# A change to a kernel

A Trainium2 kernel in raw Bass. Each change is traced through the code before it is run; then its result is given, and at the end why.

## The inputs

From the reference program:

~~~python
D_MODEL = 1024
BATCH = 1
SEQ = 512
DEPTH = 2
A_HEADS = 4
A_DK = 128
A_DV = 128
A_KD = A_HEADS * A_DK
A_WIDTH = A_HEADS * A_DV
A_CHUNK = 64
B_Q_HEADS = 8
B_KV_HEADS = 2
B_HEAD_DIM = 64
B_WIDTH = B_Q_HEADS * B_HEAD_DIM
B_KV_WIDTH = B_KV_HEADS * B_HEAD_DIM
WINDOW = 128
ROPE_DIM = B_HEAD_DIM // 4
ROPE_THETA = 500000.0
AB_IN_WIDTH = 2 * A_KD + 2 * A_WIDTH + B_WIDTH + 2 * B_KV_WIDTH
AB_OUT_WIDTH = A_WIDTH + B_WIDTH
POOL_WINDOWS = (2, 4, 8, 16)
POOL_GROUPS = 4
POOL_GROUP = D_MODEL // POOL_GROUPS
D_FF = 2816
CONV_WIDTH = 3
N_EVEN = (DEPTH + 1) // 2
N_ODD = DEPTH // 2
ALPHA = (2.0 * DEPTH) ** 0.25
BETA = (8.0 * DEPTH) ** -0.25
LN_EPS = 1e-5
RMS_EPS = 1e-6
F32 = jnp.float32
CTX_LEN = 256
GRID_W = 64
N_EVEN_2 = (DEPTH + 1) // 2
N_ODD_2 = DEPTH // 2
N_MOD = 6
EPS = 1e-6
MIX_WIDTH = D_MODEL
FOURIER_WIDTH = MIX_WIDTH // 2
FOURIER_GROUPS = 4
FOURIER_GROUP_DIM = FOURIER_WIDTH // FOURIER_GROUPS
GLA_HEADS = 4
GLA_DV = GLA_VAL_WIDTH // GLA_HEADS
def setup_inputs(seed=0):
    out = dict(first_inputs(seed))
    for name, value in second_inputs(seed + 1).items():
        if name != "x":
            out[name + "_2"] = value
    return out
def setup_inputs(seed=0):
    import zlib
    import numpy as np
    out = dict(_drawn_inputs(seed))
    spreads = {}
    factors = {'hgrn_norm_g': 8.0,
     'attn_sinks': 8.0,
     'pool_scale': 8.0,
     'ffn_conv_b': 8.0,
     'g_norm_mix_2': 3.739,
     'g_norm_ffn_2': 3.175,
     'g_norm_final_2': 2.723,
     'g_gla_out_2': 7.183,
     'g_q_2': 8.0,
     'g_k_2': 8.0,
     'b_ffn_conv_2': 3.739}
    for name, (base, spread) in spreads.items():
        noise = np.random.default_rng([zlib.crc32(name.encode()), seed]).standard_normal(out[name].shape)
        drawn = base * np.exp(spread * noise) if base else spread * noise
        out[name] = __import__('jax').numpy.asarray(drawn.astype(out[name].dtype))
    for name, factor in factors.items():
        out[name] = (out[name] * factor).astype(out[name].dtype)
    return out
~~~

## The kernel

This version passes the check below. Parts that the changes do not touch are left out, as marked.

~~~python
from contextlib import ExitStack, contextmanager
import numpy as np
import concourse.bass as bass
from concourse import mybir
F32 = mybir.dt.float32
F32R = mybir.dt.float32r
I32 = mybir.dt.int32
U8 = mybir.dt.uint8
ALU = mybir.AluOpType
ACT = mybir.ActivationFunctionType
AX = mybir.AxisListType
P = 128
D = 1024
KD = D // P
CTX, LAT = 256, 512
TALL = CTX + LAT
CHUNK = 128
# ... lines 18 to 21 left out
NMOD = 6 * KD
JW = 192
JOBS = 6 * D // JW
START_JOBS = -(-2 * D // JW)
# ... lines 26 to 37 left out
class Ticket:
    def __init__(self, counter, value, loop):
        self.counter, self.value, self.loop = counter, value, loop
class Counter:
    def __init__(self, name, sem):
        self.name, self.sem, self.value = name, sem, 0
# ... lines 44 to 46 left out
class Program:
# ... lines 48 to 53 left out
    def wait(self, engine, *tickets):
        due = []
        for t in tickets:
            if t is None:
                continue
            value = t.value
            if t.loop is not None and t.loop.closed:
                value += (t.loop.count - 1) * t.loop.strides.get(t.counter.name, 0)
            inside = t.loop is not None and not t.loop.closed
            key = (engine, t.counter.name, inside)
            if self.waited.get(key, -1) >= value:
                continue
            self.waited[key] = value
            if inside:
                value = self.engines[engine].snap(value + t.loop.index * t.loop.strides.get(t.counter.name, 0))
            due.append((t.counter.sem, value))
        for sem, value in due:
            self.engines[engine].wait_ge(sem, value)
    def previous(self, t):
        return Ticket(t.counter, t.value - t.loop.strides[t.counter.name], t.loop)
    def done(self, name, instruction, step=1):
        c = self.counters[name]
        instruction.then_inc(c.sem, step)
        c.value += step
        return Ticket(c, c.value, self.loop)
    def at(self, name):
        return Ticket(self.counters[name], self.counters[name].value, self.loop)
    def pe(self, instruction):
        return self.done("pe", instruction)
    def act(self, instruction):
        return self.done("act", instruction)
    def dve(self, instruction):
        return self.done("dve", instruction)
    def pool(self, instruction):
        return self.done("pool", instruction)
    @contextmanager
    def repeat(self, count, **strides):
        start = {k: c.value for k, c in self.counters.items()}
        self.waited = {}
        with self.nc.Fori(0, count) as i:
            loop = self.loop = Loop(i, count, strides)
            yield i
        made = {k: c.value - start[k] for k, c in self.counters.items() if c.value != start[k]}
        assert made == strides, f"a pass of this loop adds {made}"
        loop.closed, self.loop, self.waited = True, None, {}
        for k, n in strides.items():
            self.counters[k].value += (count - 1) * n
class Kernel:
    def __init__(self, nc, ctx, ins, out):
        self.nc, self.ins, self.out = nc, ins, out
        self.p = Program(nc, ctx)
# ... lines 105 to 110 stand in the diff
        self.free_hl = [None, None]
        self.free_ps = [[], []]
        sb = lambda name, shape, dt=F32: ctx.enter_context(nc.sbuf_tensor(name, shape, dt))
        self.x = sb("x", [P, KD, TALL])
        self.h_hi = sb("h_hi", [P, KD, TALL], F32R)
        self.h_lo = sb("h_lo", [P, KD, TALL], F32R)
        self.w_raw = [sb(f"w_raw{i}", [P, FG * P]) for i in range(2)]
        self.w_hi = [sb(f"w_hi{i}", [P, FG * P], F32R) for i in range(2)]
        self.w_lo = [sb(f"w_lo{i}", [P, FG * P], F32R) for i in range(2)]
        self.ones = sb("ones", [P, P])
        self.ident = sb("ident", [P, P])
        self.mods1 = sb("mods1", [P, 2, NMOD])
        self.mods2 = sb("mods2", [P, 2, NMOD, 2])
        self.small = sb("small", [P, SMALL_COLS])
        self.mean = sb("mean", [P, LAT])
        self.rstd = sb("rstd", [P, TALL])
        self.coef = sb("coef", [P, 4, 2, KD])
        self.c_act = sb("c_act", [P, 3 * KD])
        self.rows = nc.dram_tensor("mod_rows", (4, 2, 6 * D), F32, kind="Internal").ap()
        self.modulations_done = []
        self.columns_read = None
        self.tmp = [sb(f"tmp{i}", [P, LAT]) for i in range(2)]
        self.ps = ctx.enter_context(nc.psum_tensor("ps", [P, 8, BANK], F32))
        self.x_done = self.h_done = self.coef_read = self.bank_free = self.mods_made = self.rstd_free = None
        self.h_plain = [None] * KD
        self.x_tile, self.tmp_free = [None] * KD, [[], []]
    def col(self, name, i=0, n=1):
        at = SMALL[name][0] + i
        return self.small[:, at:at + n]
    def fetch_tile(self, s, name, n, kt):
# ... lines 141 to 147 left out
    def split_tile(self, s, kt):
        p, nc = self.p, self.nc
        raw, hi, lo = (t[s][:, 0:kt * P] for t in (self.w_raw, self.w_hi, self.w_lo))
        p.wait("act", self.loaded[s], self.free_hl[s])
        high = p.act(nc.scalar.activation(hi, raw, ACT.Copy))
        p.wait("dve", high)
        self.low[s] = self.free_w[s] = p.dve(nc.vector.tensor_tensor(lo, raw, hi.bitcast(F32), ALU.subtract))
# ... lines 155 to 190 left out
    both = [(0, CTX, 0), (CTX, LAT, 1)]
    return both if tokens == TALL else both[1:]
class Stream:
    def __init__(self, k, name, first, count, hi, lo, tokens, ready=None):
        self.k, self.name, self.first, self.count, self.kt = k, name, first, count, ORDER[k.tile][2]
        self.hi, self.lo, self.tokens = hi, lo, tokens
        self.ready = list(k.h_ready[:self.kt]) if ready is None else ready
        self.kept = {}
        self.jobs = self.made = None
        assert ORDER[k.tile][:2] == (name, first) and ORDER[k.tile + count - 1][:2] == (name, first + count - 1)
    def host(self, jobs):
        self.jobs = jobs
        jobs.start(self.k.tile % 2)
        return self
    def hosted(self, n, back):
        return not isinstance(n, int) or 0 <= n - back < self.jobs.count
    def product(self, s, low, ps):
        k, p, nc = self.k, self.k.p, self.k.nc
        p.wait("pe", low, *k.free_ps[s])
        wh = k.w_hi[s][:, 0:self.kt * P].rearrange("p (k n) -> p k n", n=P)
        wl = k.w_lo[s][:, 0:self.kt * P].rearrange("p (k n) -> p k n", n=P)
        for c in range(self.kt):
            if self.ready:
                p.wait("pe", self.ready[c])
            for n, (a, b) in enumerate(((wh, self.hi), (wh, self.lo), (wl, self.hi))):
# ... lines 216 to 223 left out
    def step(self, n, s, consume):
        k = self.k
        ps = k.ps[:, 2 * s:2 * s + 2, :]
        product = self.product(s, k.low[s], ps)
# ... lines 228 to 236 left out
        if self.jobs is not None:
            if self.hosted(n, 2):
                self.jobs.store(n - 2, s)
            if self.hosted(n, 1):
                self.jobs.reduce(1 - s)
        k.add_sums()
        if self.made is not None:
            self.take(n - 1, 1 - s, consume)
        if self.jobs is not None and self.hosted(n, 0):
            self.jobs.compute(n, s)
        self.made = product
    def take(self, n, s, consume):
        self.k.free_ps[s] = list(consume(n, s, self.k.ps[:, 2 * s:2 * s + 2, :], self.made))
    def run(self, consume, **strides):
# ... lines 251 to 253 left out
        if self.jobs is not None:
            nv = len(self.jobs.vectors)
# ... lines 256 to 265 left out
        if self.jobs is not None:
            passes = min(passes, (self.jobs.count - peeled) // 2)
        if passes < 2:
            tiles(range(count))
        else:
            tiles(range(peeled))
            with p.repeat(passes, **total) as i:
                carry = lambda t: t and Ticket(t.counter, t.value, p.loop)
# ... lines 274 to 276 left out
                k.low = [carry(t) for t in k.low]
                k.loaded = [carry(t) for t in k.loaded]
                self.kept = {name: carry(t) for name, t in self.kept.items()}
                self.made = carry(self.made)
                if self.jobs is not None:
                    self.jobs.kept = {name: carry(t) for name, t in self.jobs.kept.items()}
                    self.jobs.made = carry(self.jobs.made)
# ... lines 284 to 288 left out
        if self.jobs is not None:
            for n in range(count, self.jobs.count + 2):
                slot = (s0 + n) % 2
                self.jobs.store(n - 2, slot)
                if self.hosted(n, 1):
                    self.jobs.reduce(1 - slot)
            k.modulations_done = self.jobs.read_all()
class Sums:
    def __init__(self, k, tokens, square):
        self.k, self.tokens, self.square, self.count = k, tokens, square, 0
    def add(self, f, written):
        k, p, nc = self.k, self.k.p, self.k.nc
        first, stop = self.count == 0, self.count == KD - 1
        if first:
            p.wait("pe", k.ones_set, k.bank_free, k.columns_read)
        self.count += 1
        for t0, tn, bank in segments(self.tokens):
            value = k.x[:, f, t0:t0 + tn]
            i = k.next_tmp()
            if self.square:
                p.wait("act", written, *k.tmp_free[i])
                squared = p.act(nc.scalar.activation(k.tmp[i][:, 0:tn], value, ACT.Square))
                p.wait("pe", squared)
                value = k.tmp[i][:, 0:tn]
            else:
                p.wait("pe", written)
            self.done = p.pe(nc.tensor.matmul(k.ps[:, 6 + (bank if self.tokens == TALL else 0), 0:tn], k.ones[:, :],
                                              value, start=first, stop=stop))
            if self.square:
                k.tmp_free[i] = [self.done]
# ... lines 319 to 326 left out
class Modulations:
    def __init__(self, space, block, layer, first, count, vectors):
# ... lines 329 to 331 left out
        self.raw, self.part, self.term, self.made = space.raw, space.part, space.term, None
        self.acc, self.row = ([t[:, 0:nv, :] for t in ts] for ts in (space.acc, space.row))
        self.kept = {"stored0": k.p.at("r0"), "stored1": k.p.at("r1")}
        self.after = list(k.modulations_done)
    def fetch(self, j, s, *after):
# ... lines 337 to 344 left out
        self.kept[f"loaded{s}"] = p.done(f"m{s}", k.nc.sync.dma_start(
# ... lines 346 to 349 left out
    def compute(self, j, s):
        k, p, nc = self.k, self.k.p, self.k.nc
        static = isinstance(j, int)
        ready = [self.kept[f"loaded{s}"], self.kept.get(f"reduced{s}"), k.c_done if static else None]
        c = lambda v, kk: k.c_act[:, v * KD + kk:v * KD + kk + 1]
        made = [None] * len(self.vectors)
# ... lines 356 to 370 left out
        parts, made = made[-1], [None] * len(self.vectors)
# ... lines 372 to 384 left out
        self.made = made[-1]
        if not static or j + 2 < self.count:
            self.fetch(j + 2, s, self.made)
    def reduce(self, s):
        k, p, nc = self.k, self.k.p, self.k.nc
        p.wait("pe", self.made, self.kept.get(f"taken{s}"), k.ones_set)
# ... lines 391 to 393 left out
        self.kept[f"reduced{s}"] = p.pe(last)
    def store(self, j, s):
        k, p, nc = self.k, self.k.p, self.k.nc
        p.wait("act", self.kept[f"reduced{s}"], self.kept[f"stored{s}"])
        n = len(self.vectors) * JW
        row = self.row[s][:, :, :].rearrange("p v n -> p (v n)")
        read = self.kept[f"taken{s}"] = p.act(nc.scalar.activation(row, k.ps[0:1, 4 + s, 0:n], ACT.Copy))
# ... lines 401 to 407 left out
        self.kept[f"stored{s}"] = p.done(
            f"r{s}", nc.sync.dma_start(out.unsqueeze(0), self.row[s][:, :, :]), 16)
        self.stores = [self.kept["stored0"], self.kept["stored1"]]
    def read_all(self):
        return [self.made, *self.stores]
class Stages(Kernel):
# ... lines 414 to 421 left out
    def condition_start(self):
# ... lines 423 to 425 left out
        with ExitStack() as ctx:
            jobs = Modulations(Space(self, ctx, "start"), 0, 0, 0, START_JOBS, [0])
            jobs.start(0)
            for n in range(jobs.count):
                jobs.compute(n, n % 2)
                jobs.reduce(n % 2)
                jobs.store(n, n % 2)
            self.modulations_done = jobs.read_all()
        self.columns_of(0, 0, [0], 0, 2 * KD)
    def rotary_table(self, i):
# ... lines 436 to 442 left out
        p.wait("dve", self.angles, self.rstd_free, *self.tmp_free[i])
        made = p.dve(nc.vector.tensor_scalar(turns, ang, float(1.0 / TWO_PI), quarter, ALU.mult, ALU.add))
        p.wait("dve", made)
        made = p.dve(nc.vector.tensor_scalar(turns, turns, 12582912.0, -12582912.0, ALU.add, ALU.add))
# ... lines 447 to 452 left out
        made = p.dve(nc.vector.tensor_scalar(dst, dst, quarter * TWO_PI, 3.1415925, ALU.add, ALU.min))
# ... lines 454 to 457 left out
    def columns_of(self, block, layer, vectors, f0, f1):
        p, nc = self.p, self.nc
        n, nv = f1 - f0, len(vectors)
        mods = self.mods1 if block == 0 else self.mods2
        turn = self.rstd[0:NMOD, 0:2 * P].rearrange("f (v c) -> f v c", v=2)
        rows = self.rows[block * 2 + layer, :, :].rearrange("v (f c) -> v f c", c=P)
        for v in range(nv):
            p.wait("sp", *self.modulations_done, self.rstd_free)
            loaded = p.done("turn", nc.sync.dma_start(turn[0:n, v, :], rows[ROW_OF[vectors[v]], f0:f1, :]), 16)
        p.wait("pe", loaded, self.columns_read)
        for v in range(nv):
            last = nc.tensor.matmul(self.ps[:, 7, v * n:(v + 1) * n], turn[0:n, v, :], self.ident[0:n, 0:n],
                                    is_transpose=True, start=True, stop=True)
        self.rstd_free = turned = p.pe(last)
        p.wait("dve", turned, self.consts)
        bias = self.col("ada_b" if block == 0 else "mod_b", layer * NMOD + f0, n)
        for v in range(nv):
            out = mods[:, layer, f0:f1] if block == 0 else mods[:, layer, f0:f1, SEG_OF[vectors[v]]]
            made = p.dve(nc.vector.tensor_tensor(out, self.ps[:, 7, v * n:(v + 1) * n], bias, ALU.add))
        self.columns_read = self.mods_made = made
        p.wait("dve", made)
        for m in (KD, 4 * KD):
            if f0 <= m < f1:
                for v in range(nv):
                    out = mods[:, layer, m:m + KD] if block == 0 else mods[:, layer, m:m + KD, SEG_OF[vectors[v]]]
                    self.mods_made = p.dve(nc.vector.tensor_scalar(out, out, 1.0, None, ALU.add))
    def mod(self, block, layer, m, f, seg=1):
        at = m * KD + f if isinstance(f, int) else f + m * KD
        at = slice(at, at + 1) if isinstance(at, int) else bass.ds(at, 1)
        if block == 0:
            return self.mods1[:, layer, at]
        return self.mods2[:, layer, at, seg]
    def split(self, f, t0, tn, value, made):
        p, nc = self.p, self.nc
        hi, lo = self.h_hi[:, f, t0:t0 + tn], self.h_lo[:, f, t0:t0 + tn]
        p.wait("act", made)
        high = p.act(nc.scalar.activation(hi, value, ACT.Copy))
# ... lines 495 to 500 stand in the diff
            p, nc = self.p, self.nc
            p.wait("dve", product, x_ready if isinstance(n, int) else None)
            for t0, tn, bank in segments(tokens):
                g = self.mod(block, layer, m, n, seg=bank) if gate is None else gate(n)
                x = self.x[:, n if isinstance(n, int) else bass.ds(n, 1), t0:t0 + tn]
                if not isinstance(n, int):
                    x = x.rearrange("p o t -> p (o t)")
                done = p.dve(nc.vector.scalar_tensor_tensor(x, ps[:, bank, 0:tn], g, x, ALU.mult, ALU.add))
            self.x_done = done
            if self.sums is not None:
                self.due.append((n, done))
            return (done,)
        return consume
    def reciprocal_root(self, r, total, width, eps, made):
        p, nc = self.p, self.nc
        p.wait("act", made, self.rstd_free)
        log = self.bank_free = p.act(nc.scalar.activation(r, total, ACT.Ln, scale=1.0 / width, bias=self.col(EPS_COL[eps])))
        p.wait("act", log)
        return p.act(nc.scalar.activation(r, r, ACT.Exp, scale=-0.5))
    def coefficients(self, block, layer, m, which, seg):
        p, nc = self.p, self.nc
        scale, shift = (self.mods1[:, layer, i * KD:(i + 1) * KD] if block == 0 else
                        self.mods2[:, layer, i * KD:(i + 1) * KD, seg] for i in (m + 1, m))
        g, b, ga, ba = (self.coef[:, i, seg, :] for i in range(4))
        p.wait("dve", self.mods_made, self.consts, self.coef_read)
        if block == 1:
            made = p.dve(nc.vector.tensor_tensor(g, scale, self.col(which, layer * KD, KD), ALU.mult))
            p.dve(nc.vector.tensor_copy(b, shift))
            return p.at("dve")
        made = p.dve(nc.vector.tensor_tensor(b, scale, self.col("ln_b", which * KD, KD), ALU.mult))
        p.dve(nc.vector.tensor_tensor(g, scale, self.col("ln_g", which * KD, KD), ALU.mult))
        p.dve(nc.vector.tensor_scalar(ga, self.col("ln_g", which * KD, KD), ALPHA, None, ALU.mult))
        p.dve(nc.vector.tensor_scalar(ba, self.col("ln_b", which * KD, KD), ALPHA, None, ALU.mult))
        p.wait("dve", made)
        return p.dve(nc.vector.tensor_tensor(b, b, shift, ALU.add))
    def modulated(self, f, t0, tn, xr, seg, made, plain=None):
        p, nc = self.p, self.nc
        g, b = self.coef[:, 0, seg, f:f + 1], self.coef[:, 1, seg, f:f + 1]
        i = self.next_tmp()
        h = self.tmp[i][:, 0:tn] if plain is None else plain[:, f, :]
# ... lines 541 to 548 stand in the diff
    def layer_norm(self, which, layer=None, m=None, plain=None):
        p, nc = self.p, self.nc
        t0, tn = CTX, LAT
        mean, r = self.mean[:, :], self.rstd[:, t0:t0 + tn]
        ready = self.coefficients(0, layer, m, which, 1) if m is not None else None
        self.add_sums()
        p.wait("act", self.sums.done)
        made = self.bank_free = p.act(nc.scalar.activation(mean, self.ps[:, 6, 0:tn], ACT.Copy, scale=1.0 / D))
        self.sums = Sums(self, LAT, True)
        for f in range(KD):
            x = self.x[:, f, t0:t0 + tn]
            p.wait("dve", made)
            self.x_tile[f] = p.dve(nc.vector.tensor_tensor(x, x, mean, ALU.subtract))
            self.sums.add(f, self.x_tile[f])
        rstd = self.reciprocal_root(r, self.ps[:, 6, 0:tn], D, LN_EPS, self.sums.done)
        self.sums = None
        p.wait("dve", rstd, ready)
        if m is not None:
            p.wait("pool", ready)
        for f in range(KD):
            x = self.x[:, f, t0:t0 + tn]
            xr = p.dve(nc.vector.tensor_tensor(x, x, r, ALU.mult))
            if m is None:
                p.wait("dve", xr)
                self.x_tile[f] = p.dve(nc.vector.tensor_scalar(x, x, self.col("ln_g", which * KD + f),
                                                               self.col("ln_b", which * KD + f), ALU.mult, ALU.add))
            else:
                value = self.modulated(f, t0, tn, x, 1, xr, plain)
# ... lines 577 to 582 stand in the diff
        p, nc = self.p, self.nc
        g, b = self.coef[:, 0, 1, :], self.coef[:, 1, 1, :]
        p.wait("dve", self.mods_made)
        p.dve(nc.vector.tensor_copy(g, self.mods1[:, 0, KD:2 * KD]))
        ready = p.dve(nc.vector.tensor_copy(b, self.mods1[:, 0, 0:KD]))
        for f in range(KD):
            x = self.x[:, f, LATS]
# ... lines 590 to 595 stand in the diff
        for _, _, bank in segments(tokens):
            ready = self.coefficients(1, layer, m, gain, bank)
        self.add_sums()
        roots = {}
        for t0, tn, bank in segments(tokens):
            roots[bank] = self.reciprocal_root(self.rstd[:, t0:t0 + tn], self.ps[:, 6 + (bank if tokens == TALL else 0), 0:tn],
                                               D, EPS, self.sums.done)
        self.sums = None
        for f in range(KD):
            for t0, tn, bank in segments(tokens):
                x = self.x[:, f, t0:t0 + tn]
                i = self.next_tmp()
                xr = self.tmp[i][:, 0:tn]
                p.wait("dve", roots[bank], ready, *self.tmp_free[i])
                scaled = p.dve(nc.vector.tensor_tensor(xr, x, self.rstd[:, t0:t0 + tn], ALU.mult))
# ... lines 611 to 618 stand in the diff
        with ExitStack() as ctx:
            sb = lambda name, shape, dt=F32: ctx.enter_context(nc.sbuf_tensor(f"{name}_{block}{layer}", shape, dt))
            t_first = TALL - tokens
            g_hi, g_lo = sb("g_hi", [P, FG, tokens], F32R), sb("g_lo", [P, FG, tokens], F32R)
            conv = [sb("conv_u", [P, TALL]), sb("conv_v", [P, TALL])]
            act = sb("silu_u", [P, TALL])
            g = sb("gated", [P, TALL])
            self.job_space = Space(self, ctx, f"{block}{layer}") if hosting else None
            cw, cb, parts = ("fcw", "fcb", 1) if block == 0 else ("cw2", "cb2", 2)
            base_w, base_b = SMALL[cw][0], SMALL[cb][0]
            down_done = self.h_done
            for half in range(2):
                up = Stream(self, f"up{block}{layer}", half * 2 * FG, 2 * FG, self.h_hi, self.h_lo, tokens)
                if hosting:
                    up.host(hosting.pop(0)(self.job_space))
                def taps(j, part, tap):
                    width = parts * 3 * FT
                    at = base_w + layer * width + (part * 3 + tap) * FT + half * FG
                    return self.small[:, at + j:at + j + 1] if isinstance(j, int) else self.small[:, bass.ds(j + at, 1)]
                def bias(j, part):
                    at = base_b + layer * parts * FT + part * FT + half * FG
                    return self.small[:, at + j:at + j + 1] if isinstance(j, int) else self.small[:, bass.ds(j + at, 1)]
                def convolve(j, part, ps, product, kept):
                    out = conv[part]
                    shifts = ((2, 0), (1, 1), (0, 2)) if block == 0 else ((1, 0), (0, 1), (-1, 2))
                    p.wait("act", product, kept)
                    for t0, tn, bank in segments(tokens):
                        centre = next(tap for d, tap in shifts if d == 0)
                        first = p.act(nc.scalar.activation(out[:, t0:t0 + tn], ps[:, bank, 0:tn], ACT.Identity,
                                                           scale=taps(j, part, centre), bias=bias(j, part)))
                    last = first
                    for d, tap in shifts:
# ... lines 651 to 653 left out
                        for t0, tn, bank in segments(tokens):
                            lo, hi = max(d, 0), tn + min(d, 0)
                            o = out[:, t0 + lo:t0 + hi]
                            last = p.dve(nc.vector.scalar_tensor_tensor(o, ps[:, bank, lo - d:hi - d], taps(j, part, tap),
# ... lines 658 to 660 left out
                def consume(n, s, ps, product):
# ... lines 662 to 665 left out
                    if is_u:
                        made = convolve(j, 0, ps, product, up.kept.get("silu"))
                        p.wait("act", made, up.kept.get("gated"))
                        up.kept["silu"] = p.act(nc.scalar.activation(act[:, tall], conv[0][:, tall], ACT.Silu))
                        return (made,)
                    where = j if isinstance(j, int) else bass.ds(j, 1)
                    hi, lo = g_hi[:, where, :], g_lo[:, where, :]
                    if not isinstance(j, int):
                        hi, lo = hi.rearrange("p o t -> p (o t)"), lo.rearrange("p o t -> p (o t)")
                    if block == 1:
                        made = convolve(j, 1, ps, product, up.kept.get("gated"))
                        p.wait("dve", made, up.kept["silu"], up.kept.get("low"))
                        gated = p.dve(nc.vector.tensor_tensor(g[:, tall], act[:, tall], conv[1][:, tall], ALU.mult))
                        read = made
                    else:
                        p.wait("dve", product, up.kept["silu"], up.kept.get("low"))
                        read = gated = p.dve(nc.vector.tensor_tensor(g[:, tall], act[:, tall], ps[:, 1, 0:LAT], ALU.mult))
                    up.kept["gated"] = gated
                    p.wait("act", gated, down_done)
                    high = p.act(nc.scalar.activation(hi, g[:, tall], ACT.Copy))
                    p.wait("dve", high)
                    low = up.kept["low"] = p.dve(nc.vector.tensor_tensor(lo, g[:, tall], hi.bitcast(F32), ALU.subtract))
                    self.g_ready = [*self.g_ready[1:], low]
# ... lines 689 to 712 left out
    def keep(self, dst, tokens, scale=1.0, func=ACT.Copy):
        t_first = TALL - tokens
        def consume(n, s, ps, product):
            p, nc = self.p, self.nc
            p.wait("act", product, self.z_free if isinstance(n, int) else None)
            for t0, tn, bank in segments(tokens):
# ... lines 719 to 721 left out
                self.z_done = p.act(nc.scalar.activation(at, ps[:, bank, 0:tn], func, scale=scale))
            return (self.z_done,)
        return consume
    def straight(self, name, first, count, tokens, consume, **strides):
        Stream(self, name, first, count, self.h_hi, self.h_lo, tokens).run(consume, **strides)
    def decayed_products(self, steps, att, masks, q, k, combs, diagonal, units, made, zeroed, scale=1.0,
# ... lines 728 to 731 left out
        def prepare(i):
# ... lines 733 to 742 left out
            p.dve(nc.vector.tensor_tensor(cc[:, :, left], mid, bb[:, :, left], ALU.subtract))
            ready = p.dve(nc.vector.tensor_tensor(cc[:, :, right], bb[:, :, right], mid, ALU.subtract))
# ... lines 745 to 770 left out
    def products_to(self, att, lhs, rhs, units, made, mask):
        p, nc = self.p, self.nc
        last = None
        for b0 in range(0, len(units), 8):
            pair = (b0 // 8) % 2
            group = units[b0:b0 + 8]
            p.wait("pe", made, self.att_free[pair])
            for i, (rows, cols) in enumerate(group):
                out = self.ps[:, 4 + 2 * pair + i // 4, (i % 4) * P:(i % 4 + 1) * P]
                last = nc.tensor.matmul(out, lhs[rows, cols], rhs[rows, cols], start=True, stop=True)
            last = p.pe(last)
            p.wait("dve", last)
            n = len(group)
            got = self.ps[:, 4 + 2 * pair:6 + 2 * pair, :].rearrange("p b (i t) -> p (b i) t", t=P)[:, 0:n, :]
            self.att_free[pair] = self.att_done = p.dve(nc.vector.copy_predicated(
                att[:, b0:b0 + n, :], mask.unsqueeze(1).to_broadcast([P, n, P]), got))
        return last
    def even_mixer1(self):
        p, nc, ins = self.p, self.nc, self.ins
        self.z_free = None
        NC = LAT // CHUNK
        with ExitStack() as ctx:
            sb = lambda name, shape, dt=F32: ctx.enter_context(nc.sbuf_tensor(name, shape, dt))
            z = sb("z1", [P, 22, LAT])
            v = sb("v1", [P, NC, 5 * P])
            with ExitStack() as inner:
                st = Stream(self, "in1", 0, 22, self.h_hi, self.h_lo, LAT)
                st.host(Modulations(Space(self, inner, "in1"), 0, 0, START_JOBS, JOBS - START_JOBS, [0]))
                keep = self.keep(z, LAT)
                def consume(n, s, ps, product):
                    kept = keep(n, s, ps, product)
                    if isinstance(n, int) and n in (19, 20):
# ... lines 803 to 813 stand in the diff
            self.rotation_loaded = p.done("turn", nc.sync.dma_start(self.rotation, ins["rot1"]), 16)
            z_done = self.z_done
            self.hgrn(ins, z, v, z_done)
            self.window_attention(ins, z, zk, v, z_done)
            self.sums = Sums(self, LAT, False)
            self.straight("out1", 0, KD, LAT, self.residual(0, 0, 2, LAT), dve=2)
    def hgrn(self, ins, z, v, z_done):
        p, nc = self.p, self.nc
        H, NC = 4, LAT // CHUNK
        W = H * LAT
        with ExitStack() as ctx:
            sb = lambda name, shape, dt=F32: ctx.enter_context(nc.sbuf_tensor(name, shape, dt))
            flat = lambda a, i: a[:, i:i + H, :].rearrange("p h t -> p (h t)")
            q, f, gate = flat(z, 0), flat(z, 4), flat(z, 8)
            k = sb("hk", [P, W])
            b = sb("hb", [P, W])
            comb = sb("hcomb", [P, W])
            att = sb("hatt", [P, H * NC, P])
            kd_t = flat(z, 18).rearrange("p (n c) -> p n c", c=P)
            state = f.rearrange("p (h c v) -> p h c v", h=H, c=NC)
            reset = self.mean
            masks = sb("hmasks", [P, LEVELS + 1, P], U8)
            lb = sb("hlb", [P, 4 * H])
            loaded = self.load(reset[:, :], ins["reset1"], self.angles_read)
            loaded, zeroed = self.load_masks(masks, "masks1", att, None)
# ... lines 839 to 845 stand in the diff
            p.wait("dve", made)
            made = p.dve(nc.vector.tensor_tensor(prob, e, raw, ALU.mult))
            p.wait("dve", made)
            made = p.dve(nc.vector.tensor_tensor(raw, prob, prob, ALU.subtract))
            p.wait("dve", made)
            lower = p.dve(nc.vector.tensor_scalar(one_less, raw, -1.0, 1.0, ALU.mult, ALU.add))
            p.wait("dve", self.kept)
            made = p.dve(nc.vector.tensor_scalar(f, f, -1.0, 40.0, ALU.mult, ALU.min))
            p.wait("act", made, *self.modulations_done)
            made = p.act(nc.scalar.activation(k[:, :], f, ACT.Exp))
            p.wait("act", made)
            made = p.act(nc.scalar.activation(f, k[:, :], ACT.Ln, bias=1.0))
            p.wait("act", made)
            made = p.act(nc.scalar.activation(f, f, ACT.Exp, scale=-1.0))
            p.wait("dve", made, lower)
            made = p.dve(nc.vector.tensor_tensor(k[:, :], k[:, :], f, ALU.mult))
            p.wait("dve", made)
            for h in range(H):
                at = slice(h * LAT, (h + 1) * LAT)
                p.dve(nc.vector.tensor_scalar(k[:, at], k[:, at], one_less[:, h:h + 1], None, ALU.mult))
                gates = p.dve(nc.vector.tensor_scalar(f[:, at], f[:, at], one_less[:, h:h + 1], raw[:, h:h + 1],
                                                      ALU.mult, ALU.add))
            p.wait("act", gates)
            logs = p.act(nc.scalar.activation(f, f, ACT.Ln))
            silu = p.act(nc.scalar.activation(gate, gate, ACT.Silu))
            p.wait("dve", logs, loaded)
            for h in range(H):
                at = slice(h * LAT, (h + 1) * LAT)
                summed = p.dve(nc.vector.tensor_tensor_scan(b[:, at], reset[:, :], f[:, at], 0.0, ALU.mult, ALU.add))
            units = [(slice(0, P), slice(h * LAT + c * CHUNK, h * LAT + (c + 1) * CHUNK))
# ... lines 876 to 881 left out
            made = p.dve(nc.vector.tensor_tensor(v3(comb[:, :]), ends.to_broadcast([P, H * NC, CHUNK]), v3(b[:, :]), ALU.subtract))
# ... lines 883 to 895 left out
            p.wait("pe", self.evicted, self.att_free[0], self.att_free[1])
# ... lines 897 to 920 left out
            for h, at in enumerate(heads):
                p.wait("act", outs[h], kd_read, zero)
                copied = p.act(nc.scalar.activation(comb[:, at], self.ps[:, 4 + h, :], ACT.Copy))
# ... lines 924 to 933 left out
            for h, at in enumerate(heads):
# ... lines 935 to 939 left out
                self.h_done = self.split(h, CTX, LAT, o, made)
            self.att_free = [self.h_done, self.h_done]
    def transposes(self, dst, src, units, made):
        p, nc = self.p, self.nc
        for b0 in range(0, len(units), 8):
            pair = (b0 // 8) % 2
            group = units[b0:b0 + 8]
            p.wait("pe", made, self.att_free[pair])
# ... lines 948 to 955 left out
            self.att_free[pair] = self.evicted = p.act(nc.scalar.activation(dst[:, b0:b0 + n, 0:rows_n], got, ACT.Copy))
        return last
    def window_attention(self, ins, z, zk, v, z_done):
        p, nc = self.p, self.nc
        NB, QT, NQ = LAT // P, 4, 8
        with ExitStack() as ctx:
# ... lines 962 to 971 left out
            loaded = self.load(mask[:, :], ins["wmask"], self.h_done)
            rotated, roped = [], None
            for j in range(QT + 1):
                x = z[:, 12 + j, :] if j < QT else zk[:, 0, :]
                bank = j % 2
                p.wait("pe", self.rotation_loaded, z_done, *((rotated[j - 2],) if j > 1 else self.free_ps[j]))
                got = p.pe(nc.tensor.matmul(self.ps[:, bank, :], rot[:, 0, :], x, start=True, stop=True))
                p.wait("dve", got, self.tables, roped, self.h_done)
# ... lines 980 to 984 left out
            self.tmp_free = [[roped], [roped]]
            for g in range(2):
                p.wait("pe", roped, *rotated, self.h_done)
                got = p.pe(nc.tensor.matmul(self.ps[:, 4 + g, :], rot[:, 1 + g, :], zk[:, 0, :], start=True, stop=True))
                p.wait("act", got)
                keys = p.act(nc.scalar.activation(kk[:, g, :], self.ps[:, 4 + g, :], ACT.Copy))
# ... lines 991 to 994 left out
            free_s, free_pt = [self.h_done, self.h_done], [self.h_done, self.h_done]
# ... lines 996 to 1005 left out
            def softmax(n, scored):
# ... lines 1007 to 1018 left out
                p.dve(nc.vector.tensor_tensor(es[:, :], self.col("sinks", 0, NQ), m[:, :], ALU.subtract))
                made = p.dve(nc.vector.tensor_tensor(sn, sn, m[:, :].unsqueeze(2).to_broadcast([P, NQ, nk]), ALU.subtract))
# ... lines 1021 to 1032 left out
            for n in range(NB):
# ... lines 1034 to 1047 left out
                moved = p.act(nc.scalar.activation(pn[:, 0:nu, :], ps[:, 0:nu // 4, :].rearrange("p b (i t) -> p (b i) t", t=P),
                                                   ACT.Copy))
# ... lines 1050 to 1058 left out
                mixed_out = p.act(nc.scalar.activation(o[:, :, n * P:(n + 1) * P], ps[:, 0, :].rearrange("p (i t) -> p i t", t=P),
                                                       ACT.Copy))
# ... lines 1061 to 1065 left out
            for f in range(QT):
                self.h_done = self.split(4 + f, CTX, LAT, o[:, f, :], free)
            self.att_free = [self.h_done, self.h_done]
    def pool_mixer(self, layer, which):
        p, nc, ins = self.p, self.nc, self.ins
        with ExitStack() as ctx:
# ... lines 1072 to 1096 left out
            for f in range(KD):
                src, made = wide[f - 6] if f >= 6 else window(f, wins[2 * (f % 2):2 * (f % 2) + 2])
                p.wait("dve", made)
                made = p.dve(nc.vector.scalar_tensor_tensor(src, src, 1.0 / (2 << (f // 2)), h[:, f, :], ALU.mult, ALU.subtract))
                self.h_done = wins_free[f % 2] = self.split(f, CTX, LAT, src, made)
            for g in range(4):
                at = slice(2 * g, 2 * g + 2)
                Stream(self, "pool", 2 * g, 2, self.h_hi[:, at, :], self.h_lo[:, at, :], LAT, self.h_ready[at]).run(
# ... lines 1105 to 1107 left out
    def even_mixer2(self):
        p, nc, ins = self.p, self.nc, self.ins
        T = TALL
        with ExitStack() as ctx:
# ... lines 1112 to 1114 left out
            with ExitStack() as inner:
                more = inner.enter_context(nc.sbuf_tensor("z2more", [P, 8, T], F32))
                self.z_free = self.h_done
                self.straight("in2", 0, 9, T, self.keep(z, T), act=4)
                self.straight("in2", 9, 8, T, self.keep(more, T), act=4)
                z_done = self.z_done
                for f in range(4):
                    units = [(slice(0, P), slice(t * P, (t + 1) * P)) for t in range(T // P)]
                    self.transposes(v[:, :, f * P:(f + 1) * P], more[:, f, :], units, z_done)
                self.z_free = self.evicted
                self.fourier(inner, more, z_done)
# ... lines 1126 to 1128 left out
    def fourier(self, ctx, more, z_done):
# ... lines 1130 to 1136 left out
        p.wait("sp", *self.tmp_free[0])
# ... lines 1138 to 1142 left out
        for g in range(4):
            p.wait("pe", loaded, z_done, done, self.att_free[0], self.att_free[1])
# ... lines 1145 to 1149 left out
            rows = p.act(nc.scalar.activation(a, self.ps[:, 4:7, :].rearrange("p b (i c) -> p (b i) c", c=2 * P), ACT.Copy))
# ... lines 1151 to 1161 left out
            p.act(nc.scalar.activation(f[:, 0:CTX], self.ps[:, 4, 0:CTX], ACT.Copy))
            made = p.act(nc.scalar.activation(f[:, CTX:TALL], self.ps[:, 5, 0:LAT], ACT.Copy))
            done = self.split(g, 0, TALL, f, made)
        self.h_done = done
        self.att_free = [done, done]
    def gla(self, z, v):
# ... lines 1168 to 1170 left out
        with ExitStack() as ctx:
# ... lines 1172 to 1182 left out
            start = self.h_done
# ... lines 1184 to 1188 left out
            def gates(d):
                loga, e, b0 = logas[d], b[d][:, :], 4 - 4 * d
                p.wait("pe", wg_loaded, self.h_done, *self.free_ps[0], *self.free_ps[1])
# ... lines 1192 to 1201 left out
                if d == 1:
                    self.tmp_free[0], self.free_ps = [got], [[x], [x]]
# ... lines 1204 to 1210 left out
                made = p.dve(nc.vector.scalar_tensor_tensor(loga, loga, 0.0, e, ALU.min, ALU.subtract))
# ... lines 1212 to 1215 left out
                if d == 1:
                    p.wait("dve", made)
                    n3 = lambda a: a.rearrange("p (n c) -> p n c", c=CHUNK)
                    made = p.dve(nc.vector.tensor_tensor(e, e, loga, ALU.subtract))
# ... lines 1220 to 1237 left out
            kept = p.dve(nc.vector.tensor_copy(ends[:, 0, :].unsqueeze(2), v3(e0)[:, :, CHUNK - 1:CHUNK]))
            p.wait("dve", kept)
            made = p.dve(nc.vector.tensor_tensor(v3(comb[:, :]), ends[:, 0, :].unsqueeze(2).to_broadcast([P, 2 * NC, CHUNK]), v3(e0), ALU.subtract))
# ... lines 1241 to 1250 left out
            p.wait("act", kept)
# ... lines 1252 to 1254 left out
            made = p.dve(nc.vector.tensor_tensor(v3(e1), ends[:, 1, :].unsqueeze(2).to_broadcast([P, 2 * NC, CHUNK]), v3(e1), ALU.subtract))
# ... lines 1256 to 1269 left out
            for n in range(NC - 1):
                for d in range(2):
                    c, nxt = orders[d][n], orders[d][n + 1]
                    bank = 4 + 2 * d + n % 2
                    p.wait("pe", *stepped, self.att_free[0], self.att_free[1])
# ... lines 1275 to 1286 left out
            for h in range(H):
# ... lines 1288 to 1300 left out
                for t0, tn, bank in segments(T):
                    copied = p.act(nc.scalar.activation(o[:, t0:t0 + tn], self.ps[:, b0 + bank, 0:tn], ACT.Copy))
                p.wait("act", copied)
                for t0, tn, bank in segments(T):
                    i = self.next_tmp()
                    p.wait("act", *self.tmp_free[i])
# ... lines 1307 to 1310 left out
                    self.tmp_free[i] = [summed]
# ... lines 1312 to 1321 left out
                self.h_done = self.split(4 + h, 0, T, o, made)
                free_o[h % 2] = self.h_done
            self.att_free = [self.h_done, self.h_done]
    def attention(self):
# ... lines 1326 to 1328 left out
        with ExitStack() as ctx:
# ... lines 1330 to 1337 left out
            self.z_free = self.h_done
            self.load(cos[:, :], ins["cos2"], self.h_done)
# ... lines 1340 to 1345 left out
            z_done = self.z_done
            for f in range(2):
                units = [(slice(0, P), slice(t * P, (t + 1) * P)) for t in range(NS)]
                self.transposes(v[:, :, f * P:(f + 1) * P], vf[:, f, :], units, z_done)
            z_done = self.evicted
# ... lines 1351 to 1354 left out
            roots, rooted, logs, summed = [], [], [z_done] * 4, []
            for i in range(len(parts) + 1):
                if i < len(parts):
# ... lines 1358 to 1360 left out
                    p.wait("act", z_done, *self.tmp_free[tmp_i])
# ... lines 1362 to 1364 left out
                    self.tmp_free[tmp_i] = [summed[i]]
# ... lines 1366 to 1395 left out
            free_bank, free_t = [z_done, z_done], [logs[0], logs[1]]
# ... lines 1397 to 1425 left out
            for h in range(NH):
                sl = h % 2
                ready = probs[sl]
                for j in range(NS):
# ... lines 1430 to 1437 left out
                    else:
                        p.wait("act", got, free_pt, normed[-1])
                        free_t[0] = p.act(nc.scalar.activation(pt[:, j, :], self.ps[:, 4, :], ACT.Copy))
# ... lines 1441 to 1451 left out
                copied = p.act(nc.scalar.activation(o[:, sl, :], self.ps[:, 6 + sl, :], ACT.Copy))
                free_o[sl] = self.h_done = self.split(h, CTX, LAT, o[:, sl, :], copied)
            self.att_free = [self.h_done, self.h_done]
            self.free_ps = [[self.h_done], [self.h_done]]
# ... lines 1456 to 1468 left out
def build(nc, ins, out):
    with ExitStack() as ctx:
        k = Stages(nc, ctx, ins, out)
        k.att_free, k.z_free = [None, None], None
# ... lines 1473 to 1481 left out
        k.ffn(0, 0, LAT, Sums(k, LAT, False), [
# ... lines 1483 to 1486 left out
            lambda: k.columns_of(0, 1, [0], 0, NMOD)])
        k.pool_mixer(1, 1)
        k.layer_norm(2, 1, 3)
        k.ffn(0, 1, LAT, Sums(k, LAT, False), [
# ... lines 1491 to 1494 left out
            lambda: (k.columns_of(1, 0, [1, 2], 0, NMOD), k.columns_of(1, 1, [1, 2], 0, 2 * KD),
                     k.columns_of(1, 1, [2], 2 * KD, NMOD))])
# ... lines 1497 to 1560 left out
def layout(inputs):
# ... lines 1562 to 1593 left out
    low = np.concatenate([w[:, 2048:2064], np.zeros((D, P - 16), np.float32)], 1)
    a["in2"] = tiles(np.concatenate([w[:, 512:1024], w[:, 1536:2048], low, w[:, 1024:1536], w[:, 0:512]], 1))
# ... lines 1596 to 1611 left out
~~~

## The check

Each version is built for the chip and then run in the instruction-level simulator with its race detector on. The run must end, and the outputs must be finite and agree with the reference within bounds. A version can fail by a data race, a semaphore race, a deadlock, NaN or inf, wrong values, a read of memory that it has not written, or a refusal by the build. The simulator fills memory that was never written with NaN and refuses most reads of bytes that still belong to an earlier tile.

## Change 1, to the kernel above

~~~diff
--- before.py
+++ after.py
@@ -105,6 +105,7 @@
         self.tile = 0
         self.loaded, self.low = [None, None], [None, None]
         self.h_ready = [None] * KD
+        self.rest = None
         self.sums, self.due = None, []
         self.tmp_turn = 0
         self.free_w = [None, None]
@@ -495,6 +496,22 @@
         p.wait("dve", high)
         self.h_ready[f] = p.dve(nc.vector.tensor_tensor(lo, value, hi.bitcast(F32), ALU.subtract))
         return self.h_ready[f]
+    def split_later(self, f, t0, tn, value, made, i):
+        p, nc = self.p, self.nc
+        hi, lo = self.h_hi[:, f, t0:t0 + tn], self.h_lo[:, f, t0:t0 + tn]
+        p.wait("act", made)
+        high = p.act(nc.scalar.activation(hi, value, ACT.Copy))
+        self.split_rest()
+        self.rest = (f, i, lo, value, hi, high)
+    def split_rest(self):
+        if self.rest is None:
+            return
+        p, nc = self.p, self.nc
+        f, i, lo, value, hi, high = self.rest
+        p.wait("dve", high)
+        low = p.dve(nc.vector.tensor_tensor(lo, value, hi.bitcast(F32), ALU.subtract))
+        self.h_ready[f] = self.h_done = low
+        self.tmp_free[i], self.rest = [low], None
     def residual(self, block, layer, m, tokens, gate=None):
         x_ready = self.x_done
         def consume(n, s, ps, product):
@@ -541,8 +558,7 @@
         p.wait("dve", made, *(self.tmp_free[i] if plain is None else ()))
         value = p.dve(nc.vector.tensor_scalar(h, xr, g, b, ALU.mult, ALU.add))
         if plain is None:
-            self.h_done = self.split(f, t0, tn, h, value)
-            self.tmp_free[i] = [self.h_done]
+            self.split_later(f, t0, tn, h, value, i)
         else:
             self.h_done = self.h_plain[f] = value
         return value
@@ -577,6 +593,7 @@
                 p.wait("pool", value)
                 self.x_tile[f] = p.pool(nc.gpsimd.tensor_scalar(x, x, self.coef[:, 2, 1, f:f + 1], self.coef[:, 3, 1, f:f + 1],
                                                                 ALU.mult, ALU.add))
+        self.split_rest()
         self.rstd_free = xr
         self.x_done = self.coef_read = self.x_tile[KD - 1]
     def modulate_first(self):
@@ -590,6 +607,7 @@
             value = self.modulated(f, CTX, LAT, x, 1, ready)
             p.wait("pool", value)
             self.x_tile[f] = p.pool(nc.gpsimd.tensor_scalar(x, x, ALPHA, None, ALU.mult))
+        self.split_rest()
         self.x_done = self.coef_read = self.x_tile[KD - 1]
     def rms_modulate(self, layer, m, gain, tokens):
         p, nc = self.p, self.nc
@@ -611,8 +629,8 @@
                 p.wait("dve", scaled)
                 value = p.dve(nc.vector.tensor_scalar(xr, xr, self.coef[:, 0, bank, f:f + 1], self.coef[:, 1, bank, f:f + 1],
                                                       ALU.mult, ALU.add))
-                self.h_done = self.split(f, t0, tn, xr, value)
-                self.tmp_free[i] = [self.h_done]
+                self.split_later(f, t0, tn, xr, value, i)
+        self.split_rest()
         self.rstd_free = self.coef_read = self.h_done
     def ffn(self, block, layer, tokens, sums, hosting=None):
         p, nc = self.p, self.nc
@@ -803,11 +821,12 @@
                         self.rotary_table(n - 19)
                     return kept
                 st.run(consume, act=2)
-                self.columns_of(0, 0, [0], 2 * KD, NMOD)
             for f in range(5):
                 units = [(slice(0, P), slice(t * P, (t + 1) * P)) for t in range(NC)]
                 self.transposes(v[:, :, f * P:(f + 1) * P], z[:, 17 + f, :], units, self.z_done)
             self.kept, self.z_done = self.z_done, self.evicted
+            self.columns_of(0, 0, [0], 2 * KD, NMOD)
+            self.att_free[1] = self.columns_read
             zk = z[:, 16:17, :]
             self.rotation = self.rstd[:, 0:3 * P].rearrange("p (i c) -> p i c", i=3)
             p.wait("sp", self.rstd_free)
@@ -839,7 +858,7 @@
             raw, e, prob, one_less = (lb[:, i * H:(i + 1) * H] for i in range(4))
             p.wait("dve", self.consts)
             made = p.dve(nc.vector.tensor_tensor(e, self.col("lb_raw", 0, H), self.col("lb_raw", 0, H), ALU.subtract))
-            p.wait("act", made, z_done)
+            p.wait("act", made)
             made = p.act(nc.scalar.activation(e, e, ACT.Exp))
             p.wait("dve", made)
             made = p.dve(nc.vector.reciprocal(raw, e))
~~~

### Trace

**Step 1. The hunks.**
- Constructor: adds `self.rest = None`.
- `split_later` / `split_rest`: the high half (ScalarE) is issued at once, while the low half (VectorE) is issued one tile later. They touch `h_hi`, `h_lo`, `tmp[i]`, `h_ready`, `h_done` and `tmp_free`.
- `modulated`: calls `split_later` in place of `split` when `plain is None`.
- - `layer_norm`, `modulate_first`, `rms_modulate`: a flush after the loop; in `rms_modulate` also the same call.
- `even_mixer1`: `columns_of(0, 0, [0], 2 * KD, NMOD)` moves out of the inner `ExitStack` and behind five `transposes` calls; `att_free[1] = columns_read` is added. Touches PSUM bank 7, `rstd[0:48, 0:256]`, `mods1`, and the transposes' banks.
- `hgrn`: the `exp` on `e` loses its wait on `z_done`.

**Step 2. Is a temporary overwritten before its delayed low half?** Taking `next_tmp` to alternate two buffers (its body is left out):
- f=0 takes tmp1, writes it and issues high0; `split_rest` finds `None`; rest = tile 0.
- f=1 takes tmp0, writes it and issues high1; then `split_rest` waits high0, issues low0 and sets `tmp_free[1] = [low0]`.
- f=2 takes tmp1 and waits `*self.tmp_free[1]`, which is low0. A middle f=4 waits low2 in the same way.
- f=7 issues high7, then low6; the closing `self.split_rest()` issues low7.

Each reuse waits the low half of two tiles before, and low_f itself follows high_f through `p.wait("dve", high)`. The line `self.tmp_free[i], self.rest = [low], None` closes this.

**Step 3. Do the two engines wait on each other?** ScalarE's high_{f+1} waits `made`, a VectorE instruction issued before low_f. VectorE's low_f waits high_f, issued on ScalarE before high_{f+1}. Each wait points backwards in program order, so there is no cycle.

**Step 4. `rms_modulate` with two segments per f.** `h_ready[f]` is first the context segment's low, then the latent segment's. Both increments are on the `dve` counter, VectorE's queue is strict FIFO by the Trainium skill's PSUM page, and the second value counts the first. `rstd_free = coef_read = self.h_done` is read after the flush, so it is the last low. In `layer_norm`, Pool overwrites `x` after `value`; the delayed low reads `tmp[i]`, not `x`. With `plain` given, `rest` is `None` and the flush returns.

**Step 5. `hgrn`'s lost `z_done`.** `e` lies in `lb`, newly allocated. `made` is a VectorE subtract issued after `columns_of`'s VectorE work, which waited `turned`. That waited `loaded`, whose issue waited `*self.modulations_done`. So even if this write reused bytes of the freed `Space`, it would be ordered. The first ScalarE read of `f` waits a VectorE instruction behind `p.wait("dve", self.kept)`. Nothing is lost here.

**Step 6. `columns_of` in its new place.** The SP load waits `*self.modulations_done, self.rstd_free`; `self.rstd_free = turned` then guards the rotation load. Bank 7 is read by VectorE up to `columns_read`. The later pair 1 (banks 6 and 7) waits `att_free[1]`, which is `columns_read`. That side is guarded.

**Step 7. What did the old place give the transposes?** Formerly PE executed `p.wait("pe", loaded, self.columns_read)` before the first transpose. `loaded` follows `modulations_done`, that is `[self.made, *self.stores]`, and a store DMA follows the ScalarE copy into `row`. So the old order put every read of the hosted jobs' PSUM banks before the transposes. Now the first transpose has only `p.wait("pe", made, self.att_free[pair])`. Is the last job read still ordered?

**Step 8. The tail of the stream, by number.** JOBS = 6·1024/192 = 32 and START_JOBS = ceil(2048/192) = 11, so the hosted count is 21. The stream has 22 tiles. `in1` is the first weight stream seen and `tile` starts at 0, so s0 = 0 (the assignment of s0 itself is left out, and jobs start at `self.k.tile % 2`).
- n=20, s=0: `compute(20, 0)`.
- n=21, s=1: `hosted(21, 2)` gives `store(19, 1)`; `hosted(21, 1)` gives `reduce(0)` into bank 4; `take(20)`.
- After the loop, the take of tile 21 runs in lines 284 to 288, which are left out. It has no other place, because the printed tail after them contains no `take`. It sets `z_done`.
- Tail `range(22, 23)`: n=22, slot 0: `store(20, 0)`, which is `activation(row, k.ps[0:1, 4 + s, 0:n], ACT.Copy)`, reading bank 4, partition 0, columns 0 to 191.

So this read is a ScalarE instruction issued after the one that `z_done` names.

**Step 9. The first transposes.** f=0 has `units` of 4, so `b0 = 0` and `pair = 0`. Lines 948 to 955, with the output expression, are left out. The pair guard `att_free[pair]` and `products_to`'s `4 + 2 * pair + i // 4` put pair 0, four units, at bank 4. Its PE wait is `self.z_done` (tile 21's keep) and `att_free[0]`. `build` sets that to `None`, and no printed line in `even_mixer1` or the stream sets it to the store's copy. PE waits the ticket `taken0` only in `reduce`, and no further reduce comes. `free_ps` covers banks 0 to 3 only.

**Step 10. Can ScalarE's queue order close it?** No. PE waits a count reached when the tile-21 keep completes. The store is one instruction later and first waits `reduced0` and `stored0`, the latter being the DMA of job 18. Nothing delays PE until that copy completes. PE's write over bank 4, partition 0 and ScalarE's read there are unordered. The Trainium skill's PSUM page adds that a TensorE write against a ScalarE read in one bank and quadrant is a collision, and colliding reads mostly return wrong data. The damaged row would feed columns of `mods1`.

**Step 11. Weighing.** The delayed split holds and the bank 7 handover is covered by `att_free[1] = self.columns_read`. The moved call took away the only order between the last job's copy out of bank 4 and the first transposes. The missing order exists on every schedule, so a race detector should report it before any value is compared; wrong values would be the second consequence. The remaining doubt lies in the left-out output line of `transposes` and the left-out end of `run`. The forecast is a data race on PSUM bank 4.

Verdict before the run: it fails with a data race (chance of passing: 8 in 100).

### Result

The version failed with a data race.

~~~text
PsumBankConflict: PSUM bank conflict (core 0): PE WRITE(ps) and the earlier Activation READ(ps) both use PSUM bank 4, partitions 0-31, and nothing orders them: the earlier instruction is Activation instruction #88 and engine PE is only synchronized with Activation instructions through #87.
Prior Instruction I-1298 : ACT Activation wait:S[done_r0]>=256 out=[dt.float32@m_row0_in1_set:[[384, 1], [1, 192]]] in=[dt.float32@ps_set+2048:[[4096, 1], [1, 192]], 0, 1, 0] func=ActivationFunctionType.Copy  update:S[done_act]++1
Current Instruction I-1302 :  PE Matmult wait:S[done_act]>=87 out=[dt.float32@ps_set+2048:[[4096, 128], [1, 128]]] in=[dt.float32@ident_set:[[128, 128], [1, 128]], dt.float32@z1_set+8704:[[11264, 128], [1, 128]]] start_tensor_calc=True stop_tensor_calc=True is_transpose=True tile_size=(128, 128) tile_position=(0, 0) 
~~~

## Trying a fix

Steps 8 to 10 found this fault. Activation #88 is `store(20, 0)` reading `ps` bank 4; the PE Matmult is the first transpose of `z1`, which waits only `done_act>=87`, the tile-21 keep. A repair can make PE wait count 88; `att_free[0]` guards exactly this bank pair.

~~~diff
--- before.py
+++ after.py
@@ -822,4 +822,5 @@
                     return kept
                 st.run(consume, act=2)
+                self.att_free[0] = p.at("act")
             for f in range(5):
                 units = [(slice(0, P), slice(t * P, (t + 1) * P)) for t in range(NC)]
~~~

After `st.run` the last ScalarE instruction is the store's copy, so `p.at("act")` is count 88, and `transposes` waits `att_free[0]` before its first write. That also covers the earlier copy out of bank 5. ScalarE's copy waits nothing from these transposes, so no cycle arises, and no space is added. The remaining risk is a hidden fault in the moved `columns_of`, the delayed low halves or the dropped `z_done` wait; all three look ordered. Chance of passing: 88 in 100.

The patched version passed the check.

The run confirms that a PE wait on the last ScalarE count orders the copy before the transposes; the patched version was not run on a chip. The patch cures the fault: the missing order between that copy and the first transposes, which it supplies, is the fault itself. "`p.at("act")` is count 88" also assumes that the left-out lines 401 to 407 add no ScalarE work; if they did, the ticket would be later and would still cover the copy. No hunk was tested alone, so none is proven by itself.

## Why change 1 failed

The rule, from the Trainium skill's PSUM page, is that two engines may not use one PSUM bank and quadrant unordered. In the passing kernel `columns_of` stood between the last copy and the transposes: its `p.wait("pe", loaded, self.columns_read)` put PE behind the turn DMA, whose issue waited `*self.modulations_done`. A chip would be exposed too: by that page a TensorE write and a ScalarE read that are in that bank and quadrant at the same time raise an error, and the read mostly returns wrong data (not run).

The trace in hindsight. Steps 7 to 10 decided it: the lost PE wait, the tail's `store(20, 0)` on bank 4, and a transpose waiting one ScalarE instruction too few.

Step 1 is too wide in one place: `rstd[0:48, 0:256]` is the whole `turn` view, while this call, with n = 48 - 16 = 32 and one vector, touches only `rstd[0:32, 0:128]`; step 6 stands all the same. The recounts hold: 32 jobs, 11 at the start, 21 hosted, a tail of n=22 only, and no later `reduce`, since `hosted(22, 1)` asks 21 < 21.

Step 8 inferred s0 = 0 and the place of the last take from left-out lines; step 9 inferred the transposes' bank from the pair guard. The message settles the slot through `m_row0_in1` and the bank through offset 2048. Step 2 assumed that `next_tmp` alternates two buffers; the patched version passed with the delayed split in place, which fits that but does not show the body.

To carry over. When a call that makes an engine wait is moved behind other work on that engine, list every earlier access its waits covered, including a hosted job's drain after the last tile, and check that the work now first is still ordered after those accesses wherever it uses the same PSUM bank and quadrant or the same bytes.
